# A change to a kernel

A Trainium2 kernel in raw Bass. Each change is traced through the code before it is run; then its result is given, and at the end why.

## The inputs

From the reference program:

~~~python
D_MODEL = 1024
BATCH = 1
SEQ = 512
DEPTH = 1
GRID_W = 64
CTX_LEN = 256
N_MIXERS = 2
N_A_LAYERS = (DEPTH + N_MIXERS - 1) // N_MIXERS
N_B_LAYERS = DEPTH // N_MIXERS
POOL_WINDOWS = (2, 4, 8, 16)
POOL_GROUPS = 4
POOL_GROUP_DIM = D_MODEL // POOL_GROUPS
NA_HEADS = 16
NA_HEAD_DIM = D_MODEL // NA_HEADS
WIN_H = 8
WIN_W = 16
COL_BAND = 2 * WIN_W
D_FF = 2816
CONV_W = 3
ADA_CHUNKS = 6
EPS = 1e-6
NEG_INF = -1e30
DEPTH_2 = 2
CHUNK = 64
Q_BLOCK = 128
N_HEADS = 16
HEAD_DIM = 64
D_ATT = N_HEADS * HEAD_DIM
SSM_GROUP = 16
D_SSM = D_MODEL
N_GROUPS = D_SSM // SSM_GROUP
STATE = 64
_FF_RAW = -(-8 * D_MODEL // 3)
D_FF_2 = -(-_FF_RAW // 256) * 256
N_FOX = (DEPTH_2 + 1) // 2
N_S5 = DEPTH_2 // 2
DT_MIN = 1e-3
DT_MAX = 1e-1
_drawn_inputs = setup_inputs
def setup_inputs(seed=0):
    out = dict(first_inputs(seed))
    for name, value in second_inputs(seed + 1).items():
        if name != "x":
            out[name + "_2"] = value
    return out
def setup_inputs(seed=0):
    import zlib
    import numpy as np
    out = dict(_drawn_inputs(seed))
    spreads = {}
    factors = {'ffn_conv_b': 3.846,
     'fox_q_gain_2': 4.061,
     'fox_k_gain_2': 4.102,
     's5_lam_re_2': 200.0,
     'mix_post_gain_2': 2.757,
     'ffn_post_gain_2': 3.717,
     's5_log_dt_2': 37.28,
     's5_lam_im_2': 34.456,
     's5_b_re_2': 48.048,
     's5_b_im_2': 48.224,
     's5_c_re_2': 48.864,
     's5_c_im_2': 48.12}
    for name, (base, spread) in spreads.items():
        noise = np.random.default_rng([zlib.crc32(name.encode()), seed]).standard_normal(out[name].shape)
        drawn = base * np.exp(spread * noise) if base else spread * noise
        out[name] = jnp.asarray(drawn.astype(out[name].dtype))
    for name, factor in factors.items():
        out[name] = (out[name] * factor).astype(out[name].dtype)
    return out
~~~

## The kernel

This version passes the check below. Parts that the changes do not touch are left out, as marked.

~~~python
from contextlib import ExitStack
import numpy as np
import concourse.bass as bass
from concourse import mybir
P = 128
F32 = mybir.dt.float32
F32R = mybir.dt.float32r
BF16 = mybir.dt.bfloat16
ALU = mybir.AluOpType
ACT = mybir.ActivationFunctionType
D = 1024
T = 512
TB = T // P
KT = D // P
FF = 2816
HT = FF // P
# ... lines 17 to 31 left out
CH = 16
# ... lines 33 to 44 left out
SH1, SC1, G1, SH2, SC2, G2 = (KT * i for i in range(6))
# ... lines 46 to 51 left out
UPS = 2 * HT
# ... lines 53 to 73 left out
        for first in (S_DN1, S_DN2, S_DN3):
# ... lines 75 to 83 left out
LAST = 5
TABLE_SLOT = [4 * t for t in range(4)]
EDGE = 8
# ... lines 87 to 89 left out
        self.eng, self.sem, self.n = eng, sem, 0
# ... lines 91 to 95 left out
def build(nc, dram, out):
    with ExitStack() as ctx:
# ... lines 98 to 107 left out
        def sem(name):
            return ctx.enter_context(nc.semaphore(name))
        xt = sb("xt", [TB, D])
        h_at = region(2 * KT * T)
        hh = at("hh", [KT, T], F32R, h_at)
        hl = at("hl", [KT, T], F32R, h_at + 4 * KT * T)
# ... lines 114 to 134 left out
        mods = sb("mods", [6 * KT])
# ... lines 136 to 142 left out
        ident = sb("ident", [P])
# ... lines 144 to 174 left out
        def in_hid(name, shape, dt, col):
            assert col + int(np.prod(shape)) <= HT * 2 * T, name
            return at(name, shape, dt, hid_at + 4 * col)
# ... lines 178 to 189 left out
        corr = in_hid("corr", [KT, 2, EDGE], F32, 3 * D + 512)
        csil = in_hid("csil", [D], F32, 12 * D)
        diag_gpost2 = in_hid("diag_gpost2", [KT, P], F32, 12 * D)
# ... lines 193 to 198 stand in the diff
        c_row = in_h("c_row", [D], F32, KT * T + D)
        diag_scale = in_hid("diag_scale", [KT, P], F32, 6 * D)
        rc_edge = in_h("rc_edge", [2, 4, EDGE], F32, KT * T + 8 * EDGE)
# ... lines 202 to 257 left out
        y_dram = nc.dram_tensor("y_scratch", (KT, P, T), F32, kind="Internal").ap()
        q_dram = nc.dram_tensor("q_scratch", (KT, P, 8, P), F32, kind="Internal").ap()
        bank = [ctx.enter_context(nc.psum_tensor(f"bank{i}", [P, T], F32)) for i in range(8)]
# ... lines 261 to 269 left out
        mod_done = sem("mod_done")
# ... lines 271 to 277 left out
        hi_done = sem("hi_done")
        lo_done = sem("lo_done")
        slot_mm = sem("slot_mm")
        consts = sem("consts")
        ident_done = sem("ident_done")
        ident_own = sem("ident_own")
# ... lines 284 to 289 stand in the diff
        r_x = sem("r_x")
        bandn_done = sem("bandn_done")
        diag_done = sem("diag_done")
# ... lines 293 to 305 left out
        yb_done = sem("yb_done")
# ... lines 307 to 311 left out
        hh_done = sem("hh_done")
        hl_done = sem("hl_done")
# ... lines 314 to 404 left out
        def row_at(h, qb):
            at_ = h if qb == 3 else 2 + 3 * h + qb
            return slice(at_, at_ + 1)
        WIDE, REST = [(0, 3), (1, 3)], [(0, 2), (1, 2), (0, 1), (1, 1), (0, 0), (1, 0)]
        P_AT = [0, P, 3 * P, 6 * P]
# ... lines 410 to 420 left out
        def h_view(h, q, b, half):
            tiles = h[:, 4 * half:4 * half + 4, :]
            if q == 3:
                return tiles.rearrange("p k (s j) -> p k s j", s=BLK)[:, :, :, CH * b:CH * b + CH]
            return tiles[:, :, P * b:P * b + P]
        def t_view(src, q):
            if q == 3:
                return src.rearrange("p (k j s) -> p k s j", k=4, s=BLK)
            return src.rearrange("p (k t) -> p k t", k=4)
# ... lines 430 to 439 left out
        def y_read(eng, pair, groups):
# ... lines 441 to 444 left out
            src = y_dram[i:i + 2].rearrange("i (s c) (g j) -> g c (i s) j", c=CH, g=8)
# ... lines 446 to 449 left out
        def _(sp):
            def ring_free(n):
                if n >= RING:
                    sp.wait_ge(slot_mm, n - RING + 1)
            def load_fm(n, src):
                ring_free(n)
                sp.dma_start(raw[:, n % RING, :], src).then_inc(raw_full[n % RING], 16)
# ... lines 457 to 485 left out
            def load_gains(q):
                if POST[q]:
                    sp.wait_ge(yb_done, 4 * q)
# ... lines 489 to 492 left out
            for e, t0 in enumerate((0, T - EDGE)):
                sp.dma_start(rc_row[0:1, e, :, :], dram["rcnt"][:, t0:t0 + EDGE].unsqueeze(0)).then_inc(rcnt_in, 16)
# ... lines 495 to 508 left out
            for h in range(2):
                sp.dma_start(s5s[STATE * h:STATE * h + STATE, 2, :],
                             dram["s5_log_dt"][h:h + 1, :].to_broadcast([STATE, PAIRS])).then_inc(s5_small, 16)
# ... lines 512 to 603 left out
            sp.wait_ge(slot_mm, S_S5I - TAIL)
# ... lines 605 to 643 left out
            for n in range(UPS):
# ... lines 645 to 654 left out
        def _(act):
            own = Tally(act, act_own)
            def hi(n):
                if n >= SLOTS:
                    return
                act.wait_ge(raw_full[n % RING], RAW_LANDED[n])
                act.activation(w_hi[:, n % RING, :], raw[:, n % RING, :], ACT.Copy).then_inc(hi_done, 1)
# ... lines 662 to 664 left out
            def bc_copy(i, dst, b0):
                act.wait_ge(bc_mm, i + 1)
                for h in range(2):
                    act.activation(dst[:, HALF * h:HALF * h + HALF], bank[b0 + h][:, :], ACT.Copy).then_inc(bc_done, 1)
            def diagonal(dst, cols):
                for k in range(KT):
                    part = act.activation(dst[:, k, :], ident[:, :], ACT.Copy, scale=cols[:, k:k + 1])
                part.then_inc(diag_done, 1)
            def squares_a(q, n_last):
                act.wait_ge(slot_mm, n_last + 1)
# ... lines 675 to 677 left out
                    act.activation(junk[:, b % 2, :], bank_a(q, b)[:, :], ACT.Square,
                                   scale=1 / 32, accum_out=ss_a[:, b:b + 1]).then_inc(sqa_done, 1)
            def evict_h(q, b):
# ... lines 681 to 695 stand in the diff
                        hi(first + 1)
                    act.wait_ge(blk_mm, TB * q + b + 1)
                    if b == 0:
                        act.wait_ge(sqa_done, TB * (q + 1))
                    act.activation(junk[:, b % 2, :], bank_b(q, b)[:, :], ACT.Square,
                                   scale=1 / 32, accum_out=ss_b[:, b:b + 1]).then_inc(sqb_done, 1)
                    act.wait_ge(sqb_done, TB * q + b + 1)
                    act.wait_ge(bias_done, q + 1)
                    act.activation(std1[:, b:b + 1], ss_b[:, b:b + 1], ACT.Sqrt, bias=bias_a[:, b:b + 1])\
                       .then_inc(std1_done, 1)
                    if q == LAST:
                        if b:
                            out_half(q, b - 1)
                        continue
                    if q == 0 and b == 0:
# ... lines 711 to 718 stand in the diff
                            act.wait_ge(q_out, 16 * 4 * (q // 2 + 1))
                            act.wait_ge(k_out, 16 * 4 * (q // 2 + 1))
# ... lines 721 to 725 left out
                    act.activation(std2[:, b:b + 1], ss_x[:, b:b + 1], ACT.Sqrt, bias=eps[:, 0:1])\
                       .then_inc(std2_done, 1)
                if q == LAST:
                    out_half(q, TB - 1)
                    return
                hi(first + 2)
                evict_h(q, TB - 1)
            def out_half(q, b):
                act.wait_ge(t_mm, 8 * q + 2 * b + 1)
                src = bank_a(q, 2 * (b % 2))[:, :]
                act.activation(of[:, 0:4, P * b:P * b + P], src.rearrange("p (k t) -> p k t", k=4), ACT.Copy)\
                   .then_inc(of_act, 1)
            def conv_up(first, f, base):
                for j in range(HT):
# ... lines 740 to 744 left out
                    for s in range(2):
                        hi(n + s + LEAD)
                        act.wait_ge(slot_mm, n + s + 1)
                        act.wait_ge(hid_done, HT * f + j)
                        act.activation(scr[:, 2 * s, :], bank[base + (2 * j + s) % 4][:, :], ACT.Identity,
                                       scale=convw[:, j, 4 * s + 1:4 * s + 2],
                                       bias=convw[:, j, 4 * s + 3:4 * s + 4]).then_inc(conv_mid, 1)
                    act.wait_ge(tap_done, 2 * j + 1)
                    act.activation(scr[:, 1, :], scr[:, 0, :], ACT.Gelu_apprx_tanh).then_inc(act_done, 1)
            def silu_up(first, f, base):
                for j in range(HT):
                    n = first + 2 * j
                    hi(n + LEAD)
                    act.wait_ge(slot_mm, n + 1)
                    if j >= 2:
                        act.wait_ge(val_done, HT * (f - 1) + j - 1)
                    act.activation(scr[:, j % 2, :], bank[base + (2 * j) % 4][:, :], ACT.Silu).then_inc(act_done, 1)
                    hi(n + 1 + LEAD)
            def store_tables(i, b0):
# ... lines 764 to 768 left out
                for t in range(2):
                    act.activation(w1_new[:, t, :, :].rearrange(flat), bank[b0 + t][:, :], ACT.Copy).then_inc(w1_done, 1)
                act.wait_ge(k_mm, i + 1)
                for t in range(2):
                    act.activation(kt[0:CH, 4 * t:4 * t + 4, KPAD:KW],
                                   bank[b0 + 2 + t][0:CH, :].rearrange("p (a b) -> p a b", a=4), ACT.Copy)\
                       .then_inc(kt_done, 1)
            def down(q, first, t0=None):
                for idx in range(DNS):
                    hi(first + idx + LEAD)
# ... lines 779 to 782 left out
                    act.wait_ge(slot_mm, first + idx + 1)
# ... lines 784 to 789 left out
                hi(first + DNS)
                boundary(q, first + DNS)
            def s5_small_functions(part):
                if part == 1:
                    act.wait_ge(s5_small, 16 * 12)
                    act.activation(s5s[:, 3, :], s5s[:, 2, :], ACT.Exp).then_inc(s5_act, 1)
                if part == 2:
                    act.wait_ge(s5_par, 1)
                    act.activation(s5s[:, 6, :], s5s[:, 4, :], ACT.Exp).then_inc(s5_act, 1)
                if part == 3:
# ... lines 800 to 802 left out
            def startup():
# ... lines 804 to 809 left out
                act.activation(vec_t[0:ADA_B, :], bank[7][0:ADA_B, 0:P], ACT.Copy).then_inc(vec_done, 1)
                prime(ACT.Sqrt)
                for b in range(TB):
                    act.wait_ge(xf_mm, b + 1)
                    act.activation(xt[:, b, 0:HALF], bank[2 * b][:, :], ACT.Copy).then_inc(xt_done, 1)
                for b in range(TB):
                    act.wait_ge(xf_mm, TB + b + 1)
                    act.activation(xt[:, b, HALF:D], bank[2 * b + 1][:, :], ACT.Copy).then_inc(xt_done, 1)
# ... lines 818 to 821 left out
                act.activation(std2[:, :], ss_x[:, :], ACT.Sqrt, bias=eps[:, 0:1]).then_inc(std_x, 1)
# ... lines 823 to 829 left out
                act.wait_ge(mod_done, 1)
                for k in range(KT):
                    act.wait_ge(win_mm, k + 1)
                    act.activation(v[:, k, :], bank[(k + 4) % 8][:, :], ACT.Copy, scale=amp1[:, k:k + 1]).then_inc(v_done, 1)
                act.wait_ge(mod_done, 2)
# ... lines 835 to 838 left out
            def attend_exp(jj):
                for part, heads in enumerate((WIDE, REST)):
                    act.wait_ge(mx_done, 2 * jj + part + 1)
                    for h, qb in heads:
                        r = row_at(h, qb)
                        pr = prob[:, h, P_AT[qb]:P_AT[qb] + P * (qb + 1)]
                        act.activation(pr, pr, ACT.Exp, bias=nmax[:, r], accum_out=rsum[:, r]).then_inc(exp_done, 1)
            def attend_pt(jj):
                if jj:
                    act.wait_ge(pv_mm, jj)
                for t, (src, dst) in enumerate(t_parts()):
                    act.wait_ge(pt_mm, 5 * jj + t + 1)
                    act.activation(dst, src, ACT.Copy).then_inc(pt_done, 1)
# ... lines 852 to 854 left out
            def head_scale(nxt, t):
                act.wait_ge(hs_mm, 2 * nxt + t + 1)
                act.activation(hr[:, t, :], HS_BANK[t][:, :], ACT.Ln, bias=eps[:, 0:1]).then_inc(ln_done, 1)
                act.wait_ge(ln_done, 2 * nxt + t + 1)
                act.activation(hr[:, t, :], hr[:, t, :], ACT.Exp, scale=-0.5).then_inc(hr_done, 1)
            def values_out(f, n):
                act.wait_ge(slot_mm, n + 1)
                for b in range(TB):
                    src = (bank_b(1, b) if f == 0 else bank_a(1, b))[:, :].rearrange("p (j c) -> p j c", j=4)
                    act.activation(vv[:, 4 * f + 1:4 * f + 5, P * b:P * b + P], src, ACT.Copy).then_inc(vv_done, 1)
            def fox():
                for idx in range(KT):
                    hi(S_V + idx + LEAD)
                    if idx == 4:
                        act.wait_ge(wf_in, 16 * 8)
                        act.activation(wf_hi[:, :, :], wf_raw[:, :, :], ACT.Copy).then_inc(wf_split, 1)
# ... lines 871 to 880 left out
                act.activation(lz, lz, ACT.Ln, bias=1.0).then_inc(f_act, 1)
                for i in range(-1, KT):
# ... lines 883 to 886 left out
                    if nxt is not None:
                        act.wait_ge(slot_mm, n + 1)
# ... lines 889 to 893 left out
                    if nxt is not None:
                        head_scale(nxt, 0)
                        act.wait_ge(slot_mm, n + 2)
# ... lines 897 to 899 left out
                    if nxt is not None:
                        head_scale(nxt, 1)
                        hi(n + 2 + LEAD)
                        act.wait_ge(slot_mm, n + 3)
# ... lines 904 to 913 left out
            def evict_u(i):
                act.wait_ge(slot_mm, S_S5I + i + 1)
                act.activation(us[:, i, :], bank[4 + i % 2][:, :], ACT.Copy).then_inc(ut_done, 1)
# ... lines 917 to 928 left out
            def high_y(i):
                act.wait_ge(y_in[i // 2 % 2], 16 * 8 * (i // 4 + 1))
                act.activation(hh[:, i, :], yfm[:, i, :], ACT.Copy).then_inc(yh_done, 1)
            def gate(m):
                act.wait_ge(slot_mm, S_GLU + m + 1)
# ... lines 934 to 936 left out
            def s5():
# ... lines 938 to 957 left out
                hi(S_GLU + 4)
# ... lines 959 to 974 left out
                for m in range(KT):
                    gate(m)
                    hi(S_GLU + m + 5)
                prime(ACT.Sqrt)
                for idx in range(5, KT):
                    hi(S_S5O + idx)
                squares_a(4, S_S5O + 3)
                hi(S_UP3)
# ... lines 983 to 993 left out
        def _(dve):
            own = Tally(dve, dve_own)
            def lo(n):
                if n >= SLOTS:
                    return
                dve.wait_ge(hi_done, n + 1 - S_UP1)
                dve.tensor_tensor(w_lo[:, n % RING, :], raw[:, n % RING, :], w_hi[:, n % RING, :].bitcast(F32),
                                  ALU.subtract).then_inc(lo_done, 1)
# ... lines 1002 to 1021 left out
                dve.wait_ge(sqa_done, TB * (q + 1))
                dve.tensor_scalar(bias_a[:, :], ss_a[:, :], EPS, None, ALU.add).then_inc(bias_done, 1)
            def low_h(q, b):
# ... lines 1025 to 1040 stand in the diff
                dve.tensor_copy(of[:, 4:8, P * b:P * b + P], src.rearrange("p (k t) -> p k t", k=4)).then_inc(of_dve, 1)
# ... lines 1042 to 1050 stand in the diff
                        dve.wait_ge(t_mm, 8 * q + 2 * (b - 2) + 2)
                    dve.tensor_tensor(yb[:, b % 2, :], bank_b(q, b)[:, :], gpost[:, HALF:D], ALU.mult).then_inc(yb_done, 1)
                    dve.wait_ge(std1_done, TB * q + b + 1)
# ... lines 1054 to 1057 left out
                    dve.wait_ge(yb_done, TB * q + b + 1)
# ... lines 1059 to 1062 left out
                    if q == LAST:
                        if b:
                            out_half(q, b - 1)
                        continue
# ... lines 1067 to 1081 left out
                    if q == 0 and b == 0:
                        modulation(4)
                        dve.sem_inc(mod_done, 1)
# ... lines 1085 to 1092 stand in the diff
                    for t in range(2):
                        wt = ada[:, b, t * D:(t + 1) * D]
                        dot = dve.tensor_tensor_reduce(wt, wt, csil[:, :], 1.0, 0.0, ALU.mult, ALU.add,
                                                       accum_out=dots[:, m, 2 * b + t:2 * b + t + 1])
                    dot.then_inc(ada_used[b], 1)
            def modulation(m):
# ... lines 1099 to 1101 left out
                tt(mods[:, i:i + KT], dots[:, m, :], vec[:, ADA_B + i:ADA_B + i + KT], ALU.add)
            def scaled(dst, first, name, plus):
                own.add(dve.scalar_tensor_tensor(dst[:, :], mods[:, first:first + KT], plus, vec[:, vcols(name)],
                                                 ALU.add, ALU.mult))
                own.settle()
            def diagonal(dst, cols):
                shape = [P, KT, P]
                dve.tensor_tensor(dst[:, :, :], ident[:, :].unsqueeze(1).to_broadcast(shape),
                                  cols.unsqueeze(2).to_broadcast(shape), ALU.mult).then_inc(diag_done, 1)
            def split_hid(k, p):
# ... lines 1112 to 1114 left out
                dve.tensor_tensor(hid[:, k, 1, :], p, hid[:, k, 0, :].bitcast(F32), ALU.subtract).then_inc(hid_done, 1)
            def conv_up(first, f, base):
                for j in range(HT):
                    n = first + 2 * j
                    for s in range(2):
                        lo(n + s + LEAD)
                        c, b = scr[:, 2 * s, :], bank[base + (2 * j + s) % 4]
# ... lines 1122 to 1139 left out
            def silu_up(first, f, base):
                for j in range(HT):
                    n = first + 2 * j
                    lo(n + LEAD)
                    dve.wait_ge(act_done, HT * f + j + 1)
                    dve.wait_ge(slot_mm, n + 2)
                    p = scr[:, 2 + j % 2, :]
                    dve.tensor_tensor(p, scr[:, j % 2, :], bank[base + (2 * j + 1) % 4][:, :], ALU.mult)\
# ... lines 1148 to 1150 left out
                    lo(n + 1 + LEAD)
# ... lines 1152 to 1166 left out
            def start_tables(t0):
                dve.wait_ge(slot_mm, S_DN1 if t0 == 0 else S_DN2)
# ... lines 1169 to 1226 left out
            def head_out(jj):
# ... lines 1228 to 1234 left out
                dve.tensor_tensor(vo_lo[:, jj, :], z, vo_hi[:, jj, :].bitcast(F32), ALU.subtract).then_inc(o_done, 1)
            def row_max(jj):
# ... lines 1237 to 1239 left out
                for part, heads in enumerate((WIDE, REST)):
                    dve.wait_ge(s_mm, 2 * jj + part + 1)
# ... lines 1242 to 1249 left out
            def normalize(jj):
                for part, heads in enumerate((WIDE, REST)):
                    dve.wait_ge(exp_done, 2 * QB * jj + (2 if part == 0 else 2 * QB))
# ... lines 1253 to 1292 left out
            def fox():
# ... lines 1294 to 1296 left out
                dve.wait_ge(slot_mm, S_V)
# ... lines 1298 to 1367 left out
            def gate(m):
# ... lines 1369 to 1374 left out
                dve.tensor_tensor(z_lo[:, m, :], z, z_hi[:, m, :].bitcast(F32), ALU.subtract).then_inc(z_done, 1)
# ... lines 1376 to 1392 left out
            def startup():
# ... lines 1394 to 1420 left out
                dve.sem_inc(mod_done, 1)
                dve.wait_ge(scale_done, 2)
                for s in range(2):
                    dve.wait_ge(raw_full[s], 16)
                    w = raw[:, s, :].rearrange("p (g k c) -> p g k c", g=2, k=2)
                    g = scale_bc[:, HALF * s:HALF * s + HALF].rearrange("p (g c) -> p g c", g=2).unsqueeze(2)\
                        .to_broadcast([P, 2, 2, 2 * P])
                    dve.tensor_tensor(w, w, g, ALU.mult).then_inc(lo_done, 1)
                def edges(half):
                    dve.wait_ge(v_done, 4 * half + 4)
                    for e in range(2):
                        part = v[:, 4 * half:4 * half + 4, e * (T - EDGE):e * (T - EDGE) + EDGE]
                        dve.tensor_tensor(part, part, corr[:, 4 * half:4 * half + 4, e, :], ALU.add).then_inc(corr_done, 1)
# ... lines 1434 to 1436 left out
                for e in range(2):
                    dst = corr[:, :, e, :].rearrange("p (g k) r -> p g k r", g=4)
                    own.add(dve.tensor_tensor(dst, mods[:, SH1:SH1 + KT].rearrange("p (g k) -> p g k", g=4).unsqueeze(3)
                                              .to_broadcast([P, 4, 2, EDGE]),
                                              rs[:, e, :, :].unsqueeze(2).to_broadcast([P, 4, 2, EDGE]), ALU.mult))
# ... lines 1442 to 1447 left out
                dve.sem_inc(mod_done, 1)
# ... lines 1449 to 1453 left out
                dve.sem_inc(mod_done, 1)
# ... lines 1455 to 1473 left out
        def _(pool):
# ... lines 1475 to 1482 left out
            own.add(pool.memset(ident[:, :], 0.0))
            own.settle()
            own.add(pool.affine_select(out=ident[:, :], in_=ident[:, :], compare_op=ALU.not_equal, fill=1.0, base=0,
# ... lines 1486 to 1491 stand in the diff
            pool.wait_ge(rc_done, 1)
            own.add(pool.tensor_copy(band_f[:, 0, :, PAD:PAD + EDGE], rc_edge[:, 0, :, :]))
            own.add(pool.tensor_copy(band_f[:, 2, :, P:P + EDGE], rc_edge[:, 1, :, :]))
            own.settle()
            for base, step in ((PAD, 1), (-PAD - 1, -1)):
                for g, w in enumerate(WINDOWS):
                    own.add(pool.affine_select(out=band_f[:, :, g, :], in_=band_f[:, :, g, :], compare_op=ALU.is_ge,
                                               fill=0.0, base=base + w // 2, pattern=[[0, 3], [-step, BAND]],
                                               channel_multiplier=step))
                own.settle()
            for v in range(3):
                inner = band_f[:, v, :, PAD:PAD + P]
                own.add(pool.tensor_tensor(inner, inner, ident[:, :].unsqueeze(1).to_broadcast([P, 4, P]), ALU.subtract))
# ... lines 1505 to 1508 left out
            own.add(pool.affine_select(out=causal[:, T - P:T], in_=causal[:, T - P:T], compare_op=ALU.is_ge, fill=NEG, base=0,
# ... lines 1510 to 1512 left out
            def unit_turn():
# ... lines 1514 to 1518 left out
                for e in range(3):
# ... lines 1520 to 1524 left out
                    tt(turn8[:, 0, :], v(11), v(12), ALU.subtract)
# ... lines 1526 to 1532 left out
            def turn_tables(k):
# ... lines 1534 to 1542 left out
                for e in range(6):
                    n = 2 ** e
                    last = min(2 * n + 1, NBLK)
                    src, dst, w = slice(1, last - n), slice(n + 1, last), last - n - 1
                    m_re = re[:, :, n:n + 1].to_broadcast([P, 2, w])
                    m_im = im[:, :, n:n + 1].to_broadcast([P, 2, w])
                    t1, t2 = turn_t[:, 0, :, 0:w], turn_t[:, 1, :, 0:w]
                    own.add(pool.tensor_tensor(t1, re[:, :, src], m_re, ALU.mult))
                    tt(t2, im[:, :, src], m_im, ALU.mult)
                    tt(re[:, :, dst], t1, t2, ALU.subtract)
                    own.add(pool.tensor_tensor(t1, re[:, :, src], m_im, ALU.mult))
                    tt(t2, im[:, :, src], m_re, ALU.mult)
                    tt(im[:, :, dst], t1, t2, ALU.add)
                pool.sem_inc(turn_new_done, 1)
            def s5_parameters():
# ... lines 1558 to 1581 left out
                def power(dst, src, mul):
                    n = dst.stop - dst.start
                    m_re = pw_re[:, :, mul:mul + 1].to_broadcast([P, PAIRS, n])
                    m_im = pw_im[:, :, mul:mul + 1].to_broadcast([P, PAIRS, n])
                    t1 = s5t[:, 0, 0:PAIRS * n].rearrange("p (a b) -> p a b", b=n)
                    t2 = s5t[:, 1, 0:PAIRS * n].rearrange("p (a b) -> p a b", b=n)
                    tt(t1, pw_re[:, :, src], m_re, ALU.mult)
                    tt(t2, pw_im[:, :, src], m_im, ALU.mult)
                    tt(pw_re[:, :, dst], t1, t2, ALU.subtract)
                    tt(t1, pw_re[:, :, src], m_im, ALU.mult)
                    tt(t2, pw_im[:, :, src], m_re, ALU.mult)
# ... lines 1593 to 1606 left out
                tt(v(12), v(12), v(13), ALU.subtract)
# ... lines 1608 to 1612 left out
            for i in range(KT):
                pool.wait_ge(yh_done, i + 1)
                pool.tensor_tensor(hl[:, i, :], yfm[:, i, :], hh[:, i, :].bitcast(F32), ALU.subtract).then_inc(y_done, 1)
        @block.tensor
        def _(pe):
            def passes(dst, w_h, w_l, r_h, r_l, first, last):
                pe.matmul(dst, w_h, r_h, start=first, stop=False, skip_group_check=True)
                pe.matmul(dst, w_h, r_l, start=False, stop=False, skip_group_check=True)
                return pe.matmul(dst, w_l, r_h, start=False, stop=last, skip_group_check=True)
# ... lines 1622 to 1627 left out
            def fm_slot(n, dst, rh, rl):
                pe.wait_ge(lo_done, n + 1)
                fm_part(n, dst, rh, rl, 0, KT).then_inc(slot_mm, 1)
# ... lines 1631 to 1636 left out
            def transpose_block(q, b):
                for h in range(2):
                    if q == LAST:
                        pe.wait_ge(x_done, TB * q + b + 1)
                        if b >= 2:
                            pe.wait_ge(of_act, b - 1)
                            pe.wait_ge(of_dve, b - 1)
                    else:
                        pe.wait_ge(h_tok, 8 * q + 2 * b + h + 1)
                        if b >= 2:
                            pe.wait_ge(hl_done, 8 * q + 2 * (b - 2) + h + 1)
                    if q == 0 and b < 2:
                        pe.wait_ge(bc_done, 4)
                    pe.wait_ge(ya_done, TB * (q + 1))
                    dst = bank_a(q, 2 * (b % 2) + h)
# ... lines 1652 to 1658 stand in the diff
                    for i, n in enumerate(slots):
                        if b == 0:
                            pe.wait_ge(lo_done, n + 1)
# ... lines 1662 to 1666 left out
                        elif b == TB - 1:
                            mm.then_inc(slot_mm, 1)
# ... lines 1669 to 1671 left out
                pe.sem_inc(slot_mm, 1)
                transpose_block(q, TB - 2)
                if q == LAST:
                    transpose_block(q, TB - 1)
            def half_fm(q, n, dst, half, k0, k1):
                s = n % RING
                def part(t):
                    if q == 3:
                        return by_place(t)[:, :, 2 * CH * half:2 * CH * half + 2 * CH]
                    return t[:, 2 * P * half:2 * P * half + 2 * P]
                for k in range(k0, k1):
                    if k % 4 == 0:
                        pe.wait_ge(hl_done, 8 * q + 4 * half + 3 + k // 4)
                    mm = passes(part(dst[:, :]), w_hi[:, s, P * k:P * k + P], w_lo[:, s, P * k:P * k + P],
                                part(hh[:, k, :]), part(hl[:, k, :]), half == 0 and k == 0, half == 1 and k == KT - 1)
                return mm
            def first_slots(q, n, dsts):
                pe.wait_ge(lo_done, n + 1)
                pe.wait_ge(yb_done, TB * (q + 1))
                half_fm(q, n, dsts[0], 0, 0, KT)
                pe.wait_ge(lo_done, n + 2)
                half_fm(q, n + 1, dsts[1], 0, 0, 4)
                transpose_block(q, TB - 1)
# ... lines 1695 to 1700 stand in the diff
                    mm = pe.matmul(bank[b0 + k // 4][:, P * (k % 4):P * (k % 4) + P], ones_f[:, :], diag[:, k, :],
                                   start=True, stop=True)
                mm.then_inc(bc_mm, 1)
            def hid_part(part):
# ... lines 1705 to 1712 stand in the diff
                        elif i % 2 == 0:
                            pe.wait_ge(act_done, HT * f + (i - 4) // 2 + 1)
                        else:
                            pe.wait_ge(val_done, HT * (f - 1) + (i - 4) // 2 + 1)
                    fm_slot(first + i, bank[base + i % 4][:, :], hh, hl)
                    if f == 0 and i == 16:
                        bc(2, diag_gpost2, 4)
            def make_tables(q, t, i):
                b0 = table_bank(q, t)
                if t == 0:
                    pe.wait_ge(tap_done, UPS) if q == 1 else pe.wait_ge(val_done, HT)
# ... lines 1724 to 1730 left out
                for p in range(2):
                    for r4 in range(4):
                        mm = pe.transpose(bank[b0 + p][:, P * r4:P * r4 + P], r_tab[:, p, r4, :], ident[:, :])
# ... lines 1734 to 1740 left out
            def down(q, f, first, t0=None):
# ... lines 1742 to 1753 left out
                def before_b(idx):
                    if idx == 0:
                        if f == 0:
                            pe.wait_ge(tap_done, UPS)
# ... lines 1758 to 1769 left out
            def half_slot(n, idx, banks, before):
                pe.wait_ge(lo_done, n + 1)
# ... lines 1772 to 1776 left out
                mm.then_inc(slot_mm, 1)
            def startup():
# ... lines 1779 to 1788 left out
                pe.transpose(bank[7][0:ADA_B, 0:P], vec[:, 0:ADA_B], ident[:, :]).then_inc(vec_mm, 1)
# ... lines 1790 to 1797 left out
                for h in range(2):
# ... lines 1799 to 1801 left out
                    for b in range(TB):
                        for k in range(4):
                            mm = pe.transpose(bank[2 * b + h][:, P * k:P * k + P], xf[:, 4 * h + k, P * b:P * b + P],
                                              ident[:, :])
# ... lines 1806 to 1813 left out
                for blk in range(TB):
# ... lines 1815 to 1817 left out
                    for k in range(KT):
                        mm = pe.matmul(bank[(k + 4) % 8][:, t0:t0 + hi_c - lo_c], xt[:, blk, P * k:P * k + P],
                                       band_n[:, blk, k // 2, lo_c:hi_c], start=blk == 0, stop=blk == TB - 1,
                                       skip_group_check=True)
# ... lines 1822 to 1824 left out
                pe.wait_ge(lo_done, S_POOL + 1)
# ... lines 1826 to 1829 left out
                mm.then_inc(slot_mm, 1)
                pe.wait_ge(lo_done, S_POOL + 2)
# ... lines 1832 to 1837 left out
                for b in range(2, TB):
                    pool_slot(1, b, bank_b(0, b)[:, :]).then_inc(blk_mm, 1)
                pe.wait_ge(blk_mm, TB)
# ... lines 1841 to 1847 stand in the diff
                for g in range(2):
                    for k in range(2):
                        w = slice(2 * P * (2 * g + k), 2 * P * (2 * g + k) + 2 * P)
                        mm = pe.matmul(dst[:, 2 * P * g:2 * P * g + 2 * P], v[:, 4 * s + 2 * g + k, cols], raw[:, s, w],
                                       start=g == 0 and k == 0, stop=g == 1 and k == 1, skip_group_check=True)
# ... lines 1853 to 1873 left out
            def transposes(jj):
                pe.wait_ge(p_done, 2 * QB * (jj + 1))
                def block_row(h, kb):
                    for qb in range(kb, QB):
                        at_ = P_AT[qb] + P * kb
                        mm = pe.transpose(t_at(h, kb)[:, P * (qb - kb):P * (qb - kb) + P], prob[:, h, at_:at_ + P],
                                          ident[:, :])
# ... lines 1881 to 1888 left out
            def last_transposes(qbs, done):
                pe.wait_ge(p_done, 2 * QB * (KT - 1) + done)
                for part in ([(0, 0)], [(1, 0)], [(0, 1), (0, 3)], [(1, 1), (1, 3)], [(0, 2), (1, 2)]):
                    for h, kb in part:
                        for qb in qbs:
                            if qb >= kb:
                                at_ = P_AT[qb] + P * kb
                                mm = pe.transpose(t_at(h, kb)[:, P * (qb - kb):P * (qb - kb) + P],
                                                  prob[:, h, at_:at_ + P], ident[:, :])
                    if 0 in qbs:
                        mm.then_inc(pt_mm, 1)
            def values(jj):
                for h, kb, part in PV_PARTS:
                    pe.wait_ge(pt_done, 5 * jj + part + 1)
                    r, c, w = slice(HD * h, HD * h + HD), PT_AT[kb], T - P * kb
                    mm = pe.matmul(PV_BANK[r, P * kb:T], vv[:, jj + 1, P * kb + HD * h:P * kb + HD * h + HD],
                                   pt[:, h, c:c + w], start=kb == 0, stop=kb == 2, skip_group_check=True)
                mm.then_inc(pv_mm, 1)
            def forget_logits():
                pe.wait_ge(wf_split, 2)
                pe.wait_ge(vv_done, TB)
                for k in range(KT):
                    mm = passes(bank[3][:, :], wf_hi[:, k, :], wf_lo[:, k, :], hh[:, k, :], hl[:, k, :],
# ... lines 1912 to 1924 left out
            def fox():
# ... lines 1926 to 1931 left out
                pe.wait_ge(lo_done, S_V + 1)
                pe.wait_ge(yb_done, 2 * TB)
                pe.wait_ge(hl_done, 8 + 4)
                value_part(0, 0, (0, 1))
                value_part(0, 1, (0, 1))
                pe.wait_ge(lo_done, S_V + 2)
# ... lines 1938 to 1940 left out
                pe.wait_ge(hl_done, 8 + 8)
                for idx in range(2):
                    value_part(idx, 0, (2, 3))
                    value_part(idx, 1, (2, 3)).then_inc(slot_mm, 1)
                for idx in range(2, KT):
                    pe.wait_ge(lo_done, S_V + idx + 1)
                    value_part(idx, 0, range(TB))
                    value_part(idx, 1, range(TB)).then_inc(slot_mm, 1)
                forget_logits()
                for i in range(-1, KT):
# ... lines 1951 to 1965 left out
                    pe.wait_ge(lo_done, n + 2)
# ... lines 1967 to 1972 left out
                    fm_part(n + 1, bank[1][:, :], hh, hl, 6, KT).then_inc(slot_mm, 1)
                    if i >= 0:
                        transposes(i)
                    pe.wait_ge(lo_done, n + 3)
# ... lines 1977 to 1980 left out
                    fm_part(n + 2, bank[0][:, :], hh, hl, 2, KT).then_inc(slot_mm, 1)
# ... lines 1982 to 1985 left out
            def fox_out():
# ... lines 1987 to 1990 left out
                for idx in range(3):
                    pe.wait_ge(lo_done, S_FO + idx + 1)
# ... lines 1993 to 1996 left out
                pe.wait_ge(lo_done, S_FO + 4)
                out_part(3, (0, 1), [0])
                values(KT - 1)
                for idx in range(3):
                    out_part(idx, (2, 3)).then_inc(slot_mm, 1)
                out_part(3, (2, 3), [0])
                pe.wait_ge(o_done, KT)
                out_part(3, range(TB), [1]).then_inc(slot_mm, 1)
# ... lines 2005 to 2042 left out
            def glu_part(ms, k0, k1):
                pe.wait_ge(y_done, k1)
                for m in ms:
                    if k0 == 0:
                        pe.wait_ge(lo_done, S_GLU + m + 1)
# ... lines 2048 to 2054 left out
                    if k1 == KT:
                        mm.then_inc(slot_mm, 1)
            def s5():
# ... lines 2058 to 2086 left out
                for idx in range(4):
                    n = S_S5O + idx
                    pe.wait_ge(lo_done, n + 1)
# ... lines 2090 to 2095 left out
                    mm.then_inc(slot_mm, 1)
# ... lines 2097 to 2178 left out
~~~

## The check

Each version is built for the chip and then run in the instruction-level simulator with its race detector on. The run must end, and the outputs must be finite and agree with the reference within bounds. A version can fail by a data race, a semaphore race, a deadlock, NaN or inf, wrong values, a read of memory that it has not written, or a refusal by the build. The simulator fills memory that was never written with NaN and refuses most reads of bytes that still belong to an earlier tile.

## Change 1, to the kernel above

~~~diff
--- before.py
+++ after.py
@@ -193,6 +193,8 @@
         s5s = in_hid("s5s", [20, PAIRS], F32, 13 * D)
         s5t = in_hid("s5t", [2, 4 * PAIRS], F32, 13 * D + 20 * PAIRS)
         ada = in_hid("ada", [4, 2 * D], F32, 14 * D)
+        sh_pick = in_hid("sh_pick", [2, 4, P], F32, 7 * D)
+        sh_rows = in_hid("sh_rows", [P], F32, 11 * D)
         scale_bc = at("scale_bc", [D], F32, scr_at)
         band_f = in_h("band_f", [3, 4, BAND], F32, 0)
         rc_row = in_h("rc_row", [2, 4, EDGE], F32, KT * T)
@@ -284,6 +286,9 @@
         csil_done = sem("csil_done")
         xf_mm = sem("xf_mm")
         xt_done = sem("xt_done")
+        pick_done = sem("pick_done")
+        sh_mm = sem("sh_mm")
+        sh_done = sem("sh_done")
         vec_mm = sem("vec_mm")
         vec_done = sem("vec_done")
         std_x = sem("std_x")
@@ -681,15 +686,7 @@
                 for h in range(2):
                     act.wait_ge(t_mm, 8 * q + 2 * b + h + 1)
                     src = bank_a(q, 2 * (b % 2) + h)[:, :]
-                    if q:
-                        act.activation(h_view(hh, q, b, h), t_view(src, q), ACT.Copy).then_inc(hh_done, 1)
-                        continue
-                    act.wait_ge(mod_done, 4)
-                    for k in range(4):
-                        at_ = SH2 + 4 * h + k
-                        part = act.activation(hh[:, 4 * h + k, P * b:P * b + P], src[:, P * k:P * k + P], ACT.Identity,
-                                              bias=mods[:, at_:at_ + 1])
-                    part.then_inc(hh_done, 1)
+                    act.activation(h_view(hh, q, b, h), t_view(src, q), ACT.Copy).then_inc(hh_done, 1)
             def boundary(q, first):
                 for b in range(TB):
                     if b == TB - 1 and q != LAST:
@@ -711,8 +708,11 @@
                         act.wait_ge(mod_done, 3)
                         diagonal(diag_amp2, amp2)
                         bc_copy(1, gpre, 4)
-                    if q == 0 and b == 2:
-                        hi(first)
+                    if q == 0 and b == 1:
+                        act.wait_ge(sh_mm, 1)
+                        act.activation(sh_rows[0:KT, :], bank[7][0:KT, 0:P], ACT.Copy).then_inc(sh_done, 1)
+                    if q == 0 and b:
+                        hi(first + b - 1)
                     if b:
                         if b == 1 and q in (1, 3):
                             act.wait_ge(w1_out, 16 * 4 * (q // 2 + 1))
@@ -1025,16 +1025,8 @@
                 for h in range(2):
                     dve.wait_ge(hh_done, 8 * q + 2 * b + h + 1)
                     src = bank_a(q, 2 * (b % 2) + h)[:, :]
-                    if q:
-                        dve.tensor_tensor(h_view(hl, q, b, h), t_view(src, q), h_view(hh, q, b, h).bitcast(F32),
-                                          ALU.subtract).then_inc(hl_done, 1)
-                        continue
-                    for k in range(4):
-                        at_ = SH2 + 4 * h + k
-                        part = dve.scalar_tensor_tensor(hl[:, 4 * h + k, P * b:P * b + P], src[:, P * k:P * k + P],
-                                                        mods[:, at_:at_ + 1], hh[:, 4 * h + k, P * b:P * b + P].bitcast(F32),
-                                                        ALU.add, ALU.subtract)
-                    part.then_inc(hl_done, 1)
+                    dve.tensor_tensor(h_view(hl, q, b, h), t_view(src, q), h_view(hh, q, b, h).bitcast(F32),
+                                      ALU.subtract).then_inc(hl_done, 1)
             def out_half(q, b):
                 dve.wait_ge(t_mm, 8 * q + 2 * b + 2)
                 src = bank_a(q, 2 * (b % 2) + 1)[:, :]
@@ -1042,9 +1034,9 @@
             def boundary(q, first):
                 dve.wait_ge(ya_done, TB * (q + 1))
                 for b in range(TB):
-                    if b == TB - 1 and q != LAST:
-                        if q == 0:
-                            lo(first)
+                    if q == 0 and b >= 2:
+                        lo(first + b - 2)
+                    elif b == TB - 1 and q != LAST:
                         lo(first + 1)
                     dve.wait_ge(sqb_done, TB * q + b + 1)
                     if q == LAST and b >= 2:
@@ -1085,8 +1077,11 @@
                 if q == LAST:
                     out_half(q, TB - 1)
                     return
+                if q == 0:
+                    lo(first + 2)
                 low_h(q, TB - 1)
-                lo(first + 2)
+                if q:
+                    lo(first + 2)
             def dot_parts(m, parts=range(4)):
                 for b in parts:
                     dve.wait_ge(ada_full[b], 16 * (m + 1))
@@ -1486,6 +1481,8 @@
                                        pattern=[[-1, P]], channel_multiplier=1))
             own.settle()
             pool.sem_inc(ident_done, 1)
+            pool.tensor_copy(sh_pick[0:KT, :, :, :].rearrange("p h k t -> p (h k) t"),
+                             ident[0:KT, 0:KT].unsqueeze(2).to_broadcast([KT, KT, P])).then_inc(pick_done, 1)
             for g, w in enumerate(WINDOWS):
                 own.add(pool.memset(band_f[:, :, g, :], 1.0 / w))
             own.settle()
@@ -1652,7 +1649,18 @@
                     for k in range(4):
                         cols = slice(P * (4 * h + k), P * (4 * h + k) + P)
                         src = xt[:, b, cols] if q == LAST else htok[:, b % 2, cols]
+                        if q == 0:
+                            pe.matmul(dst[:, P * k:P * k + P], src, ident[:, :], start=k == 0, stop=False, skip_group_check=True)
+                            continue
                         mm = pe.transpose(dst[:, P * k:P * k + P], src, ident[:, :])
+                    if q == 0:
+                        if b == 0 and h == 0:
+                            pe.wait_ge(mod_done, 4)
+                            pe.transpose(bank[7][0:KT, 0:P], mods[:, SH2:SH2 + KT], ident[:, :]).then_inc(sh_mm, 1)
+                            pe.wait_ge(pick_done, 1)
+                            pe.wait_ge(sh_done, 1)
+                        mm = pe.matmul(dst[:, :], sh_rows[0:KT, :], sh_pick[0:KT, h, :, :].rearrange("p k t -> p (k t)"),
+                                       start=False, stop=True, skip_group_check=True)
                     mm.then_inc(t_mm, 1)
             def tail(q, slots, k0, kts, ah, al):
                 for b in range(TB):
@@ -1695,6 +1703,18 @@
                 half_fm(q, n + 1, dsts[1], 0, 4, KT)
                 for i in range(2):
                     half_fm(q, n + i, dsts[i], 1, 0, KT).then_inc(slot_mm, 1)
+            def four_first_slots(n):
+                for i in range(4):
+                    pe.wait_ge(lo_done, n + i + 1)
+                    pe.wait_ge(yb_done, i + 1)
+                    half_fm(0, n + i, bank[i], 0, 0, 4)
+                    if i == 2:
+                        transpose_block(0, TB - 1)
+                    half_fm(0, n + i, bank[i], 0, 4, KT)
+                    if i == 0:
+                        transpose_block(0, 2)
+                for i in range(4):
+                    half_fm(0, n + i, bank[i], 1, 0, KT).then_inc(slot_mm, 1)
             def bc(i, diag, b0):
                 pe.wait_ge(diag_done, i + 1)
                 for k in range(KT):
@@ -1705,8 +1725,11 @@
                 return lambda k: hid[:, k, part, :]
             def up(q, f, first):
                 base = BANK_B[q]
-                first_slots(q, first, [bank[base], bank[base + 1]])
-                for i in range(2, UPS):
+                if q == 0:
+                    four_first_slots(first)
+                else:
+                    first_slots(q, first, [bank[base], bank[base + 1]])
+                for i in range(2 if q else 4, UPS):
                     if i >= 4:
                         if f == 0:
                             pe.wait_ge(tap_done, i - 3)
@@ -1841,7 +1864,7 @@
                 pe.sem_inc(slot_mm, 1)
                 pe.wait_ge(ya_done, TB)
                 bc(1, diag_amp2, 4)
-                for b in range(TB - 1):
+                for b in range(2):
                     transpose_block(0, b)
             def pool_slot(s, b, dst):
                 cols = slice(P * b, P * b + P)
~~~

### Trace

1. The diff, in order.
 - Names: `sh_pick` [2,4,P] goes at hid column 7*D, `sh_rows` [P] at 11*D.
 - Semaphores `pick_done`, `sh_mm` and `sh_done` are added.
 - ACT `evict_h`: the q=0 bias branch goes and a plain Copy remains.
 - ACT `boundary`: at q=0, b=1 it copies bank[7][0:8, 0:128] to `sh_rows`. `if q == 0 and b == 2: hi(first)` becomes `if q == 0 and b: hi(first + b - 1)`.
 - DVE `low_h`: the q=0 branch goes.
 - DVE `boundary`: `lo(first + b - 2)` for b=2 and 3 at q=0, with `lo(first + 2)` moved before the last `low_h` at q=0.
 - Pool: builds `sh_pick` from `ident`.
 - PE `transpose_block`: at q=0, four matmuls against `ident` plus one shift matmul, and a transpose of `mods` into bank 7.
 - PE: `four_first_slots` is added, `up` starts its loop at 4 for q=0, and startup transposes blocks 0 and 1 only.

2. Space in hid. `sh_pick` takes 1024 columns, 7D to 8D. `diag_scale` takes 6D to 7D and `corr` sits at 3D+512. `sh_rows` takes 11D to 11D+128, and `csil` starts at 12D. No printed name overlaps; lines 178 to 189, most of 98 to 174, and 202 to 257 are left out and may hold others. The later `hid` writes over these columns follow `slot_mm` waits for the first up slots, whose increments come after `transpose_block(0, TB - 1)`. That reuse is ordered.

3. Pick and shift values. `sh_pick[r, h, k, t] = ident[r, 4h+k]`, from `ident[0:KT, 0:KT]`, written after `own.settle()`; PE waits `pick_done` 1. `sh_rows[r, m] = mods[m, SH2+r]`. The matmul has K=8, M=128, N=512 and gives out[m, (k,t)] = sh_rows[4h+k, m], which is the bias formerly added per feature. Shapes and meaning agree.

4. Does the accumulation lose a part? For q=0, k=0 has `start=True` and clears the bits of the whole bank, as the Trainium skill states in its PSUM page. k=1..3 then find clear bits in their own columns and overwrite, setting them. The shift matmul has `start=False` and all 512 columns are set, so it adds everywhere. This closes at `start=k == 0`.

5. Bank 7 and the handshake. Block 0 uses banks 4 and 5 (the `bc` at 4 is guarded by `bc_done` 4), and block 1 uses 6 and 7. The transpose into bank 7 follows `ya_done` 4 and `bc_done` 4, and PE waits `sh_done` 1 before going on, so block 1 cannot overwrite bank 7 before ACT has read it. Is there a cycle? ACT at b=1 reaches `act.wait_ge(sh_mm, 1)` before the `if b:` part, where the eviction waits on `t_mm`. `mod_done` 4 comes from DVE's b=0 trip. On the printed lines there is no cycle.

6. `four_first_slots`. At i=0 it needs `yb_done` 1 and `hl_done` 3, then 4, which blocks 0 and 1 give. Block 2 is transposed after slot 0's first half, block 3 inside i=2. The second half needs `hl_done` 7 and 8. Bank i is last read by the `yb` of block i, which follows the `sqb_done` wait. Does i=3 deadlock on `lo_done` n+4? DVE's `conv_up` does `lo(n + s + LEAD)` first in its loop, and ACT's issues its `hi` before the `slot_mm` wait (lines 740 to 744 left out). Four slots in the ring at once already occur in `fox_out`, which waits `lo_done` at S_FO+4 before any slot increment. No hang is seen.

7. DVE's `lo` order at q=0: b=2 gives lo(first), b=3 gives lo(first+1), and after the loop comes lo(first+2). The `elif` keeps b=3 from doing lo(first+1) twice. Each slot is split once.

8. Is ACT's `hi` order also once per slot? Three places matter. The top of the loop keeps `if b == TB - 1 and q != LAST:` with `hi(first + 1)` below it. The changed lines give `if q == 0 and b: hi(first + b - 1)`. The end keeps `hi(first + 2)` before `evict_h(q, TB - 1)`. By hand for q=0:
 - b=0: none
 - b=1: hi(first)
 - b=2: hi(first+1)
 - b=3: hi(first+1) at the top, then hi(first+2)
 - end: hi(first+2)
 That is five calls for three slots. Before the change it was hi(first) at b=2, hi(first+1) at b=3 and hi(first+2) at the end: three calls.

9. Could a hidden edit or a guard remove the duplicates? The hunk offsets are 681 to 686 and then 711 to 708, a shift of minus eight, which is the eight lines lost in `evict_h`; nothing between them changed. `hi` is printed whole: it returns only for `n >= SLOTS`, then waits `raw_full`, writes `w_hi[:, n % RING, :]` and increments `hi_done`. There is no memory of earlier calls.

10. The consequence in memory. DVE's `lo(first+1)` at its b=3 waits `hi_done` 2 (`n + 1 - S_UP1`, first = S_UP1), which ACT's b=2 call satisfies. It then reads `w_hi[:, (first+1) % RING, :]`. ACT at the top of its b=3 writes the same bytes again. The only wait in front of that write is `raw_full`, and ACT's earlier waits at b=2 concern DVE work before `lo(first+1)`. Nothing orders this write against the DVE read.

11. The consequence in counts. After the second hi(first+1), `hi_done` is 3. DVE's `lo(first+2)` waits for 3, so it may read `w_hi` of slot first+2 before or while hi(first+2) writes it. After five calls the count is 5. lo(first+3) waits for 4, already met, so it no longer waits for hi(first+3), and every later slot has the same lead of two. The last duplicate hi(first+2) likewise has no order with DVE's read of that slot or PE's read in `half_fm` at i=2. Writing the slot again does not order the accesses, and the lead could also bring stale highs into `w_lo`.

12. Weighing. Space, shift arithmetic, PSUM flags, bank 7 and the four-slot order close on the printed lines. The duplicated `hi` calls do not. They leave ACT writes of `w_hi` unordered with DVE reads on any schedule, and this is met in the first boundary, before outputs can be compared. A wrong value would come later. All increments of `hi_done` come from ACT in order, so the unordered `w_hi` access is the more direct fault. The forecast is a data race on `w_hi` between ACT and DVE.

Verdict before the run: it fails with a data race (chance of passing: 4 in 100).

### Result

The version failed with a data race.

~~~text
RaceCondition: Single-core race (core 0)
READ(w_hi_54) without proper synchronization with prior op WRITE(w_hi_54) which is Activation instruction #75, but this READ is only synchronized with Activation instructions through #74.
Prior Instruction I-1139 : ACT Activation wait:S[raw_full3]>=16 out=[dt.float32r@w_hi_54_set+3072:[[5120, 128], [1, 1024]]] in=[dt.float32@raw_52_set+3072:[[5120, 128], [1, 1024]], 0, 1, 0] func=ActivationFunctionType.Copy  update:S[hi_done]++1
Current Instruction I-3089 : DVE TensorTensor wait:S[hi_done]>=2 out=[dt.float32r@w_lo_53_set+3072:[[5120, 128], [1, 1024]]] in=[dt.float32@raw_52_set+3072:[[5120, 128], [1, 1024]], dt.float32@w_hi_54_set+3072:[[5120, 128], [1, 1024]]] op=AluOpType.subtract  update:S[lo_done]++1
~~~

## Trying a fix

Steps 8 to 10 found it: the write is the second `hi(first + 1)` (slot 3, `raw_full3`), likely ACT #75, at the top of b=3; the reader is `lo(first + 1)`, waiting `hi_done` 2. At q=0 both old calls must go, leaving `hi(first + b - 1)`.

~~~diff
--- before.py
+++ after.py
@@ -690,5 +690,5 @@
             def boundary(q, first):
                 for b in range(TB):
-                    if b == TB - 1 and q != LAST:
+                    if q and b == TB - 1 and q != LAST:
                         hi(first + 1)
                     act.wait_ge(blk_mm, TB * q + b + 1)
@@ -729,5 +729,6 @@
                     out_half(q, TB - 1)
                     return
-                hi(first + 2)
+                if q:
+                    hi(first + 2)
                 evict_h(q, TB - 1)
             def out_half(q, b):
~~~

At q=0 the calls become first, first+1 and first+2 at b=1, 2 and 3, so `hi_done` is 3 when `conv_up` starts and each `lo` wait again counts the write it reads. DVE takes the slots in the same order, and `lo(first + 2)` precedes the last `low_h`, so no cycle shows. The remaining risk is a fault the race hid: an unprinted region under `sh_pick` or `sh_rows`, or the left-out lines before `conv_up`. Other boundaries are unchanged. Chance of passing: 80 in 100.

The patched version passed the check.

The run confirms that one `hi` call per slot removes the race and that `sh_pick`, `sh_rows` and `conv_up` hide no other fault that the check finds; it was not run on a chip. The patch cures the fault and gives up nothing of the change. No run tested either hunk alone. "both old calls must go" is too strong: `if q == 0 and b:` narrowed to b=1 would also leave one call per slot.

## Why change 1 failed

A wait orders a read behind the compute instructions whose increments it counts and the compute that came before them on the engine that made them, not behind a later increment; the duplicate's increment was the third and the wait was for two. The rule comes from the code: `lo` waits for `n + 1 - S_UP1`, which fits only if each slot has exactly one `hi`, in slot order. Before the change the three calls at b=2, at b=3 and after the loop kept that.

The lead in `hi_done` could let a later `lo` read stale highs. The Trainium skill's architecture overview calls unsynced concurrent access a real hazard, so a chip could be harmed (not run).

The trace in hindsight. The forecast was right. Step 8 decided it by listing the calls, and step 10 supplied the unordered access and step 11 the lead of `hi_done`. Steps 8 and 10 hold, and so does the lead. Step 11 goes too far in saying that `lo(first+2)` may read before `hi(first+2)` writes. The message has DVE's read at b=3 ordered through ACT #74, past the write that `hi_done` 2 counts, so DVE also follows ACT by other waits. `lo(first+2)` comes after the b=3 trip, whose waits are partly left out, and they may order it behind the first `hi(first+2)`.

The message confirms the access of step 10. The patched version settles, for the simulator, the doubts on the ring, bank 7, the shift matmul and `four_first_slots`. The count lead of step 11 is absent there, since both duplicates are gone.

Steps 2, 5 and 6 rested partly on unprinted lines: other hid names, the `bank_a` and `bank_b` maps, and `LEAD`. No run showed the stale highs of step 11.

To carry over. When a change moves or adds prefetch calls that write a ring slot and bump a counter awaited by slot number, list all calls by trip, including the untouched ones at the loop top and after it, and check that each slot is produced exactly once and in the order in which the counter is awaited.
